# A change to a kernel

A Trainium2 kernel in Tile. Each change is traced through the code before it is run; then its result is given, and at the end why.

## The inputs

From the reference program:

~~~python
D_MODEL = 1024
BATCH = 1
SEQ = 128
DEPTH = 2
DEC_BATCH = 1
DEC_SEQ = 512
PAST_LEN = 256
GRID_W = 64
D_FF = 2816
N_MOD = 9
NORM_EPS = 1e-6
CHUNK = 128
D_SSM = 256
SSM_HEADS = 4
SSM_HEAD_DIM = 64
SSM_STATE = 128
SSM_GROUPS = 2
SSM_CONV = 3
SSM_CONV_CH = D_SSM + 2 * SSM_GROUPS * SSM_STATE
SSM_IN = D_SSM + SSM_CONV_CH + 2 * SSM_HEADS
D_HY = 256
HY_ORDER = 2
HY_CONV = 3
HY_BANDS = 16
HY_EMB = 1 + 2 * HY_BANDS
HY_HIDDEN = 64
HY_FAST_DECAY = 0.3
HY_SLOW_DECAY = 1.5
HY_TARGET = 1e-2
HY_IN = (HY_ORDER + 1) * D_HY
HY_FILT = 2 * HY_ORDER * D_HY
D_RET = 256
RET_HEADS = 4
RET_HEAD_DIM = 64
RET_IN = 4 * D_RET
ATT_HEADS = 4
ATT_KV_HEADS = 2
HEAD_DIM = 64
D_ATT = ATT_HEADS * HEAD_DIM
ATT_IN = D_ATT + 2 * ATT_KV_HEADS * HEAD_DIM
WINDOW = 128
ATT_BLOCK = 128
ROPE_BASE = 10000.0
D_MIX = D_SSM + D_HY + D_RET + D_ATT
D_IN = SSM_IN + HY_IN + RET_IN + ATT_IN
kernel_name = 'hybrid_ssd_hyena_retention_swa_prefix_trunk'
~~~

The reference program's inputs, by name, type and shape:

~~~text
x_prompt: float32 [1, 128, 1024]
x_sample: float32 [1, 512, 1024]
cache_k: float32 [1, 2, 256, 2, 64]
cache_v: float32 [1, 2, 256, 2, 64]
state_ssd: float32 [1, 2, 2, 4, 128, 64]
state_ret: float32 [1, 2, 2, 4, 64, 64]
c: float32 [1, 1024]
c_ctx: float32 [1024]
w_mod: float32 [2, 1024, 9216]
b_mod: float32 [2, 9216]
norm_w: float32 [2, 3, 1024]
ffn_w_in: float32 [2, 2, 1024, 5632]
ffn_w_out: float32 [2, 2, 2816, 1024]
mix_w_in: float32 [2, 1024, 3336]
mix_w_out: float32 [2, 1024, 1024]
ssd_conv_w: float32 [2, 3, 768]
ssd_conv_b: float32 [2, 768]
ssd_dt_bias: float32 [2, 2, 4]
ssd_a_log: float32 [2, 2, 4]
ssd_d: float32 [2, 4]
ssd_norm_w: float32 [2, 256]
hy_conv_w: float32 [2, 3, 768]
hy_conv_b: float32 [2, 768]
hy_w1: float32 [2, 33, 64]
hy_b1: float32 [2, 64]
hy_w2: float32 [2, 64, 64]
hy_b2: float32 [2, 64]
hy_w3: float32 [2, 64, 1024]
hy_freq: float32 [2, 64]
hy_bias: float32 [2, 2, 256]
ret_decay_logit: float32 [2, 2, 4]
ret_gn_w: float32 [2, 256]
attn_q_norm: float32 [2, 64]
attn_k_norm: float32 [2, 64]
attn_sink: float32 [2, 4]
~~~

## The kernel

This version passes the check below. Parts that the changes do not touch are left out, as marked.

~~~python
import math
from contextlib import ExitStack, contextmanager
import numpy as np
import concourse.bass as bass
import concourse.tile as tile
from concourse import mybir
from concourse.masks import make_identity
F32 = mybir.dt.float32
F32R = mybir.dt.float32r
AF = mybir.ActivationFunctionType
ALU = mybir.AluOpType
AX = mybir.AxisListType
PSUM = bass.MemoryType.PSUM
ADD, SUB, MUL, MAX, MIN, POW = ALU.add, ALU.subtract, ALU.mult, ALU.max, ALU.min, ALU.pow
NL = 2
# ... lines 16 to 22 left out
class PCols:
    def __init__(self):
        self.n = 0
        for name, w in (
            ("norm_w", 24), ("b_mod", 72), ("ssd_cw", 18), ("ssd_cb", 6), ("hy_cw", 18), ("hy_cb", 6),
            ("ssd_nw", 2), ("gn_w", 2), ("dt_bias", 1), ("hy_b1", 1), ("hy_b2", 1), ("hy_fr", 1),
            ("a_log", 8), ("d_skip", 4), ("sink", 4), ("dlog", 8), ("dlog2", 4),
        ):
            setattr(self, name, slice(self.n, self.n + w))
            self.n += w
PC = PCols()
# ... lines 34 to 36 left out
class Trunk:
    def __init__(self, ctx, tc, I, O, tap=None):
        self.ctx, self.tc, self.nc, self.I, self.O = ctx, tc, tc.nc, I, O
        self.tap = tap or (lambda name, ap: None)
    def tt(self, out, a, b, op):
        self.nc.vector.tensor_tensor(out, a, b, op=op)
    def ts(self, out, a, s1, op0, s2=None, op1=None):
        if s2 is None:
            self.nc.vector.tensor_scalar(out, a, s1, None, op0=op0)
        else:
            self.nc.vector.tensor_scalar(out, a, s1, s2, op0=op0, op1=op1)
    def stt(self, out, a, s, b, op0, op1):
        self.nc.vector.scalar_tensor_tensor(out, a, s, b, op0=op0, op1=op1)
    def act(self, out, in_, f, **k):
        self.nc.scalar.activation(out, in_, f, **k)
    def acopy(self, out, in_):
        self.nc.scalar.copy(out, in_)
    def ccopy(self, out, in_):
        if CGACT:
            self.acopy(out, in_)
        else:
            self.nc.vector.tensor_copy(out, in_)
# ... lines 59 to 65 stand in the diff
        self.nc.tensor.transpose(out, in_, self.ident[b : b + n, b : b + n])
    def mx(self, *shape):
        t = self.mxp.tile([128, 512], F32, tag="mx", name="mx")
        return self.shaped(t, shape)
    @staticmethod
    def shaped(t, shape):
# ... lines 72 to 75 left out
        elif len(shape) == 3:
            t = t.rearrange("p (a b c) -> p a b c", a=shape[0], b=shape[1])
        elif len(shape) == 4:
            t = t.rearrange("p (a b c d) -> p a b c d", a=shape[0], b=shape[1], c=shape[2])
        return t
    def small(self, shape, tag, bufs=2, dt=F32):
        return self.sp.tile(shape, dt, tag=tag, name=tag, bufs=bufs)
    def rsqrt(self, out, in_, scale):
# ... lines 84 to 86 left out
        self.ts(v[:n, :w], in_, scale, MUL, EPS, ADD)
        self.nc.gpsimd.tensor_tensor(out, v[:n, :w], self.mhalf[:n, :w], op=POW)
    def setup(self):
        tc, nc, ctx, I = self.tc, self.nc, self.ctx, self.I
        pool = lambda name, bufs=1, **k: ctx.enter_context(tc.tile_pool(name=name, bufs=bufs, **k))
        self.cp = cp = pool("const")
        self.sp = pool("small", 2)
        self.wp = pool("w", 3)
        self.ringp = pool("ring", NB)
# ... lines 96 to 98 left out
        self.ident = cp.tile([128, 128], F32, name="ident")
        make_identity(nc, self.ident)
        self.ones = cp.tile([128, 128], F32, name="ones")
# ... lines 102 to 106 left out
        cond = cp.tile([128, 8, 2], F32, name="cond")
# ... lines 108 to 110 left out
        self.act(self.cs[:, :, 0:2], cond, AF.Silu)
        self.par = []
        for li in range(NL):
            t = cp.tile([128, PC.n], F32, name=f"par{li}")
            self.dma(t, I["par"][li])
            self.par.append(t)
        self.xnew()
        self.hw = [[cp.tile([128, 8, 322 if g == 0 else 320], F32R, name=f"h{p}{g}") for g in range(2)] for p in "hl"]
        self.hh, self.hl = ([[self.hw[p][g][:, m, 0:320] for g in range(2)] for m in range(8)] for p in range(2))
        self.mod = [cp.tile([128, 72, 2], F32, name=f"mod{li}") for li in range(NL)]
        self.sc = [cp.tile([128, 3, 8, 2], F32, name=f"sc{li}") for li in range(NL)]
        self.gate = [cp.tile([128, 3, 8, 2], F32, name=f"gate{li}") for li in range(NL)]
    def ring(self, name, n=640, dt=F32):
        return self.ringp.tile([128, n], dt, tag="ring", name=name)
    def xnew(self):
        t = [self.ring(f"x{m}") for m in range(8)]
        self.x = [[t[m][:, 320 * g : 320 * g + 320] for g in range(2)] for m in range(8)]
    def xload(self, src, behind=False):
        for g in range(2):
            for m in range(8):
                i = self.nc.sync.dma_start(out=self.x[m][g], in_=src[m, :, g * 320 : (g + 1) * 320])
                if behind:
                    self.tc.keep_in_program_order(i)
    def xspill(self, li, g):
        if g == 0:
            self.xd = self.drp.tile([8, 128, 640], F32, name=f"xd{li}")
        for m in range(8):
            self.dma(self.xd[m, :, g * 320 : (g + 1) * 320], self.x[m][g])
    def setup_mix(self):
        cp, nc, I = self.cp, self.nc, self.I
        self.tri = cp.tile([128, 2, 128], F32, name="tri")
        self.dma(self.tri, I["tri"])
        self.amask = cp.tile([128, 640], F32, name="amask")
        self.dma(self.amask, I["amask"])
        self.rope = cp.tile([128, 2, 4, 64], F32, name="rope")
# ... lines 146 to 158 stand in the diff
            ps = self.mx(256)
            for kh in range(2):
                raw = pool.tile([128, 1024], F32, tag="wms", name="wms", bufs=WMS)
                self.dma(raw, self.I["wmod"][cb, kh])
                for kt in range(4):
                    self.mm(ps[32 * kt : 32 * kt + 32, :], self.cs[:, kh * 4 + kt, :],
                            raw[:, kt * 256 : (kt + 1) * 256], start=kh == 0, stop=kh == 1)
            row = pool.tile([128, 256], F32, tag="modrow", name="modrow", bufs=2)
            self.acopy(row, ps)
            p2 = self.mx(2, 2)
            for i in range(2):
# ... lines 170 to 191 stand in the diff
                raw = pool.tile([128, 1024], F32, tag="wm", name="wm", bufs=bufs)
                self.dma(raw, self.I["wmodT"][li, mt])
                for st in range(2):
                    junk = pool.tile([128, 1024], mybir.dt.bfloat16, tag="wmj", name="wmj", bufs=1)
                    i = self.modpiece(junk, raw, cb[:, st], self.mod[li][:, mt, st : st + 1])
                    if pin:
                        self.tc.keep_in_program_order(i)
                        if st == 0:
# ... lines 200 to 211 stand in the diff
                self.act(s, self.x[m][g], AF.Square)
# ... lines 213 to 222 stand in the diff
        self.tt(dg, self.ident[:64, :64].unsqueeze(1).to_broadcast([64, 5, 64]),
                rs.unsqueeze(2).to_broadcast([64, 5, 64]), MUL)
        pb = self.mx(320)
        self.mm(pb, self.ones[:64, :], dg.rearrange("p a b -> p (a b)"))
        return pb
    def shifts(self, li, n):
# ... lines 229 to 236 stand in the diff
            for i in range(2):
                for a, b, st in GCOLS[g]:
                    self.stt(t[:, i, a:b], self.x[m + i][g][:, a:b], self.sc[li][:, n, m + i, st : st + 1], pb[:, a:b], MUL, MUL)
            hi = self.hw[0][g][:, m : m + 2, 0:320]
            self.acopy(hi, t)
            self.tt(self.hw[1][g][:, m : m + 2, 0:320], t, hi.bitcast(F32), SUB)
    def wload(self, src, n):
        raw = self.wp.tile([128, 1024], F32, tag="raw", name="raw", bufs=RB)[:, :n]
        self.dma(raw, src)
        hi = self.wp.tile([128, 1024], F32R, tag="hi", name="hi", bufs=WB)[:, :n]
        lo = self.wp.tile([128, 1024], F32R, tag="lo", name="lo", bufs=WB)[:, :n]
        self.acopy(hi, raw)
        self.tt(lo, raw, hi.bitcast(F32), SUB)
        return hi, lo
    def mm3(self, ps, parts):
        last = len(parts) - 1
        for k, (wh, wl, h, l) in enumerate(parts):
            self.mm(ps, wh, h, start=k == 0, stop=False)
            self.mm(ps, wh, l, start=False, stop=False)
            self.mm(ps, wl, h, start=False, stop=k == last)
    def unit(self, w, g, M=128):
        n = 322 if g == 0 else 320
        ps = self.mmp.tile([128, 512], F32, tag="mm", name="mm")[:M, :n]
        hi, lo = w
        self.mm3(ps, [(hi[:, k * M : (k + 1) * M], lo[:, k * M : (k + 1) * M],
                       self.hw[0][g][:, k, :n], self.hw[1][g][:, k, :n]) for k in range(8)])
        return ps
    def accumulate(self, li, n, m, g, ps):
# ... lines 265 to 271 stand in the diff
                self.tc.tile_pool(name="mods", bufs=1, side="right", reuse_waits="tile") as modp:
            mods = self.modulation(todo, modp, bufs=MBUF, pin=PIN) if todo else iter(())
            credit = 0.0
# ... lines 275 to 282 stand in the diff
                        c = slice(320 * g, 320 * g + 320)
                        pg = self.unit(wg, g)
                        if g == 0:
                            cg = mp.tile([128, 2, 2], F32, tag="cg", name="cg", bufs=3)
                            self.ccopy(cg[:, 0], pg[:, 320:322])
                        t = mp.tile([128, 320], F32, tag="sg", name="sg", bufs=3)
                        for a, b, st in GCOLS[g]:
                            self.act(t[:, a:b], pg[:, a:b], AF.Silu, bias=cg[:, 0, st : st + 1])
                        pu = self.unit(wu, g)
# ... lines 292 to 294 left out
                        for a, b, st in GCOLS[g]:
                            self.stt(p[:, a:b], pu[:, a:b], cg[:, 1, st : st + 1], t[:, a:b], ADD, MUL)
                        self.acopy(gh[:, c], p)
                        self.tt(gl[:, c], p, gh[:, c].bitcast(F32), SUB)
                        credit += 2.0 if ci == 0 else rate
                        while credit >= 1.0:
                            next(mods, None)
                            credit -= 1.0
                    G.append([(gh[:, 320 * g : 320 * g + 320], gl[:, 320 * g : 320 * g + 320]) for g in range(2)])
                if ci == len(FFN_CHUNKS) - 1:
                    for _ in mods:
                        pass
                if ci < len(FFN_CHUNKS) - 1:
                    for m in range(8):
                        hi, lo = self.wload(I["ffnoutA"][li, w, m, :, ff * 128 : (ff + nk) * 128], nk * 128)
                        for g in range(2):
                            ps = self.mmp.tile([128, 512], F32, tag="mm", name="mm")[:, :320]
# ... lines 312 to 314 left out
                        next(mods, None)
                else:
                    ws = [self.wload(I["ffnoutB"][li, w, b], 1024) for b in range(3)]
# ... lines 318 to 321 left out
                            ps = self.mmp.tile([128, 512], F32, tag="mm", name="mm")[:, :320]
# ... lines 323 to 346 left out
    def load_tables(self, pool, names=("fe", "fo", "ie")):
        I = self.I
# ... lines 349 to 356 left out
    def filters(self, layers):
        nc, I = self.nc, self.I
        out = {}
        with self.tc.tile_pool(name="filt", bufs=1, reuse_waits="tile") as p:
# ... lines 361 to 371 left out
            for li in layers:
                pm = self.par[li]
# ... lines 374 to 377 left out
                for L, f0 in ((512, 128), (128, 0)):
# ... lines 379 to 389 left out
                    for o in range(2):
# ... lines 391 to 408 left out
                        if L == 512:
                            for c in range(2):
                                for kt in range(2):
# ... lines 412 to 420 left out
                                    if c == 0:
                                        self.stt(kout[:, 1], ps[:, 1], -1.0 / 512, ev, MUL, ADD)
                                    else:
                                        self.stt(kout[:, 1], ps[:, 1], 1.0 / 512, ev, MUL, SUB)
                                    for hc in range(2):
                                        self.dma(ks[o, hc, :, c, :, kt], kout[:, :, hc * 128 : hc * 128 + 128])
                        else:
                            ps = self.mx(2, 256)
                            for c in range(2):
                                self.mm(ps[:, c], tab["c"][:, c], S[c][:, 0])
                            kco = p.tile([128, 2, 256], F32, tag="kout", name="kco")
                            self.act(kco, ps, AF.Copy, scale=1.0 / 128)
                            self.dma(kc[o], kco)
        return out
    def evacuate(self, ps, g, out, cg, func=AF.Identity):
        if g == 0:
            self.ccopy(cg, ps[:, 320:322])
        for a, b, st in GCOLS[g]:
            self.act(out(320 * g + a, 320 * g + b), ps[:, a:b], func, bias=cg[:, st : st + 1])
    def mix_unit(self, li, i, func=AF.Identity):
        w = self.wload(self.I["mixin"][li, i], 1024)
        u = self.ring(f"u{i}", 644)
# ... lines 443 to 446 left out
    def conv_unit(self, li, i, cw, cb, ncw, silu):
        pm = self.par[li]
        w = self.wload(self.I["mixin"][li, i], 1024)
        pad = self.ring("pad", 644)
        for z in (0, 129, 642):
            self.nc.gpsimd.memset(pad[:, z : z + 1], 0.0)
        cg = self.small([128, 2], "ucg", 4)
        for g in range(2):
            self.evacuate(self.unit(w, g), g, lambda a, b: pad[:, a + 1 + (a >= 128) : b + 1 + (a >= 128)], cg)
# ... lines 456 to 462 stand in the diff
            self.act(o, o, AF.Silu)
        return u
    def hyena(self, li, U, ks, kc):
        nc = self.nc
        Y = U[2]
        with self.tc.tile_pool(name="hy", bufs=1, side=SIDES["hy"], reuse_waits="tile") as p:
            tab = self.load_tables(p)
            for o in range(2):
# ... lines 471 to 474 left out
                self.acopy(vt, pt.rearrange("p a b -> p (a b)"))
                kk = p.tile([128, 2, 256], F32, tag="V0", name="ckk")
                self.dma(kk, kc[o])
                pf = self.mx(2, 256)
                for c in range(2):
                    self.mm(pf[:, c], tab["c"][:, c], vt)
# ... lines 481 to 483 left out
                self.tt(y[:, 0], t[:, 0], t[:, 1], SUB)
# ... lines 485 to 488 left out
                for h in range(2):
                    for c in range(2):
                        self.mm(pi[:, h], y[:, c, h * 128 : h * 128 + 128], tab["c"][:, 2 + c], start=c == 0, stop=c == 1)
# ... lines 492 to 494 left out
            for o in range(2):
                for h in range(2):
# ... lines 497 to 534 left out
                    py = self.mx(2, 256)
# ... lines 536 to 543 left out
        sm = lambda tag: self.small([128, 40], tag, bufs=1)[:, :w]
# ... lines 545 to 557 left out
    def ssd(self, li, UZ, UX, UB, UC, dtw):
        nc, I, O, pm = self.nc, self.I, self.O, self.par[li]
        Y = UZ
        with self.tc.tile_pool(name="ssd", bufs=1, side=SIDES["ssd"], reuse_waits="tile") as p:
# ... lines 562 to 574 left out
            la = sm([128, 5, 8], "la")
# ... lines 576 to 580 left out
            ex = sm([128, 3, 5, 8], "ex")
# ... lines 582 to 587 left out
            ec, tail, dec = ex[:, 0], ex[:, 1], ex[:, 2]
# ... lines 589 to 601 left out
            INC = []
# ... lines 603 to 630 left out
            before = lambda c, d: S0 if c == (1, 4)[d] else INC[c + (-1, 1)[d]]
# ... lines 632 to 637 left out
            def out1(c):
# ... lines 639 to 642 left out
                EE = []
# ... lines 644 to 656 left out
                M = EE[0]
# ... lines 658 to 661 left out
                py = self.mx(256)
# ... lines 663 to 670 left out
                if c > 0:
                    pn = self.mx(2, 2, 2, 64)
# ... lines 673 to 686 left out
                sq = sm([128, 256], "yt", 2)
                ss = self.small([128, 1], "ssd_ss")
                self.act(sq, y, AF.Square, accum_out=ss)
# ... lines 690 to 692 left out
            def out2(c, y, rr):
                self.ts(y, y, rr, MUL)
# ... lines 695 to 697 left out
                for h in range(2):
                    self.act(Y[h][:, 128 * c : 128 * c + 128], pt[:, h], AF.Copy, scale=pm[:, PC.ssd_nw][:, h : h + 1])
# ... lines 700 to 706 left out
    def retention(self, li, UQ, UK, UV, UG):
        nc, I, O, pm = self.nc, self.I, self.O, self.par[li]
        Y = UG
        with self.tc.tile_pool(name="ret", bufs=1, side=SIDES["ret"], reuse_waits="tile") as p:
            sm = lambda shape, name, bufs=1: p.tile(shape, F32, tag=name, name=name, bufs=bufs)
            la = sm([128, 12], "la")
            self.softplus(la, pm[:, PC.dlog.start : PC.dlog2.stop], 12, neg=True)
            self.ts(la, la, -1.0, MUL)
            D = sm([128, 4, 128], "D")
            for h in range(4):
                vt = sm([128, 2, 128], "vt", 2)
                t = [vt[:, d] for d in range(2)]
                for d in range(2):
# ... lines 720 to 731 stand in the diff
                    self.dma(S0[:, pr, d], I["state_ret"][li, d, 2 * pr : 2 * pr + 2].rearrange("h n q -> (h n) q"))
            KV, INC = [], []
            for c in range(5):
                o = 128 * c
                pt = self.mx(4, 128)
                for j, u in enumerate((UK[0], UK[1], UV[0], UV[1])):
                    self.tr(pt[:, j], u[:, o : o + 128])
                kv = sm([128, 256], f"kv{c}")
                self.acopy(kv, pt[:, 0:2].rearrange("p a b -> p (a b)"))
                KV.append(kv)
# ... lines 742 to 748 stand in the diff
                for h in range(4):
                    self.mm(pi[64 * (h % 2) : 64 * (h % 2) + 64, h // 2], kv[:, 64 * h : 64 * h + 64],
                            vt[:, h].rearrange("p d q -> p (d q)"))
                inc = sm([128, 2, 2, 64], f"inc{c}")
                self.acopy(inc.rearrange("p r d q -> p r (d q)"), pi)
                INC.append(inc)
            for d in range(2):
                for pr in range(2):
                    self.dma(O["nret"][li, d, 2 * pr : 2 * pr + 2].rearrange("h n q -> (h n) q"), INC[0][:, pr, d])
            before = lambda c, d: S0 if c == (1, 4)[d] else INC[c + (-1, 1)[d]]
# ... lines 759 to 765 stand in the diff
                M = sm([128, 2, 2, 128], "M", 2)
                Dv = D.rearrange("p (r e) t -> p r e t", e=2)
                for e in range(2):
                    pS = self.mx(2, 128)
# ... lines 770 to 799 stand in the diff
                nc.vector.tensor_reduce(vs, sq, AX.X, ADD)
                rr = self.small([128, 4], "rrr", 3)
                self.rsqrt(rr, vs, 1.0 / 64)
                return y, rr
            def out2(c, y, rr):
                o = 128 * c
                self.tt(y, y, rr.unsqueeze(2).to_broadcast([128, 4, 64]), MUL)
# ... lines 807 to 810 left out
                for h in range(2):
                    self.stt(Y[h][:, o : o + 128], pt[:, h], pm[:, PC.gn_w][:, h : h + 1], UG[h][:, o : o + 128], MUL, MUL)
# ... lines 813 to 819 left out
    def attention(self, li, UQ, UK, UV):
        nc, I, O, pm = self.nc, self.I, self.O, self.par[li]
        Y = UQ
        with self.tc.tile_pool(name="att", bufs=1, side=SIDES["att"], reuse_waits="tile") as p:
            sm = lambda shape, name, bufs=1: p.tile(shape, F32, tag=name, name=name, bufs=bufs)
            ckT = sm([128, 256], "ckT")
            self.dma(ckT, I["ckT"][li])
            cv = sm([128, 2, 128], "cv")
            self.dma(cv, I["cv"][li])
            nrow = sm([128, 6, 64], "nrow")
            self.dma(nrow, I["nrow"][li])
            kT, QK = UK, {}
            def prepare(c):
# ... lines 833 to 838 left out
                sq = sm([128, 6, 64], "sq", 3)
# ... lines 840 to 872 left out
            def scores(c):
                o = 128 * c
                if c == 0:
                    blocks = [(1, 0)]
                else:
                    blocks = ([(0, c - 1)] if c > 1 else []) + [(1, c), (2, -1), (3, -2)] + ([(4, c + 1)] if c < 4 else [])
# ... lines 879 to 883 left out
                sc = [sm([128, 640], "sc", SCB) for h in range(4)]
                for h in range(4):
                    kv = h // 2
                    rows = slice(64 * kv, 64 * kv + 64)
# ... lines 888 to 917 left out
            def values(c, sc, sums, blocks):
# ... lines 919 to 921 left out
                n1 = min(nb, 4)
# ... lines 923 to 962 left out
    def mix(self, li, kern, after_group):
        I = self.I
# ... lines 965 to 971 left out
        for name in ORDER:
            if name == "ssd":
                UZ = [self.mix_unit(li, 6 + h, AF.Silu) for h in range(2)]
                sc = [self.conv_unit(li, 8 + j, PC.ssd_cw, PC.ssd_cb, j, True) for j in range(6)]
# ... lines 976 to 1002 left out
        for part, ks in enumerate(MPARTS[:-1]):
# ... lines 1004 to 1007 left out
            for b in range(8 // per):
                hi, lo = self.wload(I[f"mixout{part}"][li, b], per * nk * 128)
                for m in range(per):
                    for g in range(2):
                        ps = self.mmp.tile([128, 512], F32, tag="mm", name="mm")[:, :320]
# ... lines 1013 to 1017 left out
        with self.tmp():
            ws = [self.wload(I[f"mixout{len(MPARTS) - 1}"][li, b], 1024) for b in range(2)]
            for g in range(2):
                for m in range(8):
                    if g and m == NPOS:
                        next(done, None)
                    ps = self.mmp.tile([128, 512], F32, tag="mm", name="mm")[:, :320]
                    parts = []
                    for k in range(2):
                        b, j = divmod(m * 2 + k, 8)
# ... lines 1028 to 1031 left out
                if g:
                    next(done, None)
                done = after_group(g)
                next(done, None)
            next(done, None)
    def store(self, g):
        for m in range(8):
            self.dma(self.O["yT"][m, :, g * 320 : (g + 1) * 320], self.x[m][g])
# ... lines 1040 to 1059 stand in the diff
                [(1, i) for i in range(TSPLIT[1], TSPLIT[2])], [(1, i) for i in range(TSPLIT[2], 9)]]
        for li in range(NL):
            def n1(g):
                if g == 0:
                    self.shifts(li, 1)
                yield from self.norm(li, 1, g)
                self.xspill(li, g)
            def n2(g):
                if g == 0:
                    self.shifts(li, 2)
                yield from self.norm(li, 2, g)
            def n3(g):
                if li + 1 < NL:
                    if g == 0:
                        self.shifts(li + 1, 0)
                    yield from self.norm(li + 1, 0, g)
# ... lines 1076 to 1082 stand in the diff
            self.mix(li, kern, n2)
            for m in range(8):
                for g in range(2):
                    self.tap(f"x2_{li}_{m}_{g}", self.x[m][g])
            if li + 1 < NL:
                if FPOS[1] == 0:
                    kern.update(self.filters([li + 1]))
            self.ffn(li, 1, todo[2 * li + 1], RATES[2 * li + 1], n3)
ORDER = ("ssd", "att", "ret")
# ... lines 1092 to 1098 left out
NXB = 2
CGACT = True
MBUF = 2
NPOS = 8
TSPLIT = 8, 3, 8
# ... lines 1104 to 1113 stand in the diff
    a = {k: np.asarray(v) for k, v in inp.items()}
    f = np.float32
    c = np.ascontiguousarray
    r = {}
    x = np.concatenate([a["x_prompt"][0], a["x_sample"][0]], axis=0)
    r["xT"] = c(x.T.reshape(8, 128, 640))
    cond = np.stack([a["c_ctx"], a["c"][0]], axis=0)
    r["cond"] = c(cond.reshape(2, 8, 128).transpose(2, 1, 0))
# ... lines 1122 to 1127 stand in the diff
    w = a["ffn_w_out"].reshape(NL, 2, 22, 128, 8, 128).transpose(0, 1, 4, 3, 2, 5)
    r["ffnoutA"] = c(w[:, :, :, :, :KMAIN].reshape(NL, 2, 8, 128, KMAIN * 128))
    w = w[:, :, :, :, KMAIN:].transpose(0, 1, 2, 4, 3, 5).reshape(NL, 2, 3, 8, 128, 128)
    r["ffnoutB"] = c(w.transpose(0, 1, 2, 4, 3, 5).reshape(NL, 2, 3, 128, 1024))
    o1, o2, o3 = 1032, 1800, 2824
# ... lines 1133 to 1135 left out
    w = a["mix_w_in"][:, :, cols].reshape(NL, 8, 128, 26, 128)
    r["mixin"] = c(w.transpose(0, 3, 2, 1, 4).reshape(NL, 26, 128, 1024))
    w = a["mix_w_in"][:, :, 1024:1032].reshape(NL, 8, 128, 8)
    r["mixdt"] = c(w.transpose(0, 2, 1, 3).reshape(NL, 128, 64))
    first = {"ssd": 0, "ret": 512, "att": 768}
    rows = np.concatenate([np.arange(256, 512)] + [np.arange(first[n], first[n] + 256) for n in ORDER])
    w = a["mix_w_out"][:, rows, :].reshape(NL, 8, 128, 8, 128)
    for part, ks in enumerate(MPARTS):
        n = len(ks) * max(1, 8 // len(ks))
        v = w[:, list(ks)].transpose(0, 3, 1, 2, 4).reshape(NL, -1, n, 128, 128)
        r[f"mixout{part}"] = c(v.transpose(0, 1, 3, 2, 4).reshape(NL, -1, 128, n * 128))
    par = np.zeros((NL, 128, PC.n), f)
    fp = lambda v: v.reshape(NL, -1, 128).transpose(0, 2, 1)
    par[:, :, PC.norm_w] = fp(a["norm_w"])
    par[:, :, PC.b_mod] = fp(a["b_mod"])
    par[:, :, PC.ssd_cw] = a["ssd_conv_w"].reshape(NL, 3, 6, 128).transpose(0, 3, 2, 1).reshape(NL, 128, 18)
    par[:, :, PC.ssd_cb] = fp(a["ssd_conv_b"])
    par[:, :, PC.hy_cw] = a["hy_conv_w"].reshape(NL, 3, 6, 128).transpose(0, 3, 2, 1).reshape(NL, 128, 18)
    par[:, :, PC.hy_cb] = fp(a["hy_conv_b"])
    par[:, :, PC.ssd_nw] = fp(a["ssd_norm_w"])
    par[:, :, PC.gn_w] = fp(a["ret_gn_w"])
    par[:, :8, PC.dt_bias] = a["ssd_dt_bias"].reshape(NL, 8, 1)
    par[:, :64, PC.hy_b1] = a["hy_b1"][:, :, None]
    par[:, :64, PC.hy_b2] = a["hy_b2"][:, :, None]
    par[:, :64, PC.hy_fr] = a["hy_freq"][:, :, None]
    par[:, :, PC.a_log] = a["ssd_a_log"].reshape(NL, 1, 8)
    par[:, :, PC.d_skip] = a["ssd_d"][:, None, :]
    par[:, :, PC.sink] = a["attn_sink"][:, None, :]
    dl = a["ret_decay_logit"]
    par[:, :, PC.dlog] = dl.reshape(NL, 1, 8)
    d2 = dl.transpose(0, 2, 1).reshape(NL, 2, 2, 2)
    par[:, :64, PC.dlog2] = d2[:, :, 0].reshape(NL, 1, 4)
    par[:, 64:, PC.dlog2] = d2[:, :, 1].reshape(NL, 1, 4)
    r["par"] = par
    nrow = np.concatenate([np.broadcast_to(a["attn_q_norm"][:, None, :], (NL, 4, 64)),
                           np.broadcast_to(a["attn_k_norm"][:, None, :], (NL, 2, 64))], axis=1)
    r["nrow"] = c(np.broadcast_to(nrow[:, None], (NL, 128, 6, 64)))
    r["ckT"] = c(a["cache_k"][0].reshape(NL, 256, 128).transpose(0, 2, 1))
    r["cv"] = c(a["cache_v"][0].reshape(NL, 2, 128, 128).transpose(0, 2, 1, 3))
# ... lines 1175 to 1179 left out
    w3[:, :, :64] = a["hy_w3"].reshape(NL, 64, 2, 2, 256).transpose(0, 3, 1, 2, 4)
    w3[:, :, 64, 0] = a["hy_bias"]
    r["hy_w3"] = w3.reshape(NL, 2, 65, 512)
# ... lines 1183 to 1188 left out
    up = (i[:, None] <= i[None, :]).astype(f)
    r["tri"] = c(np.stack([up, up.T], axis=1))
    left = np.where(i[None, :] >= i[:, None], 0, NEG).astype(f)
    right = np.where(i[None, :] <= i[:, None], 0, NEG).astype(f)
    z = np.zeros((128, 128), f)
# ... lines 1194 to 1200 stand in the diff
    for hf, pos in ((0, t // 64), (1, t % 64)):
        ang = (pos.astype(f)[:, None] * inv[None, :]).astype(f).astype(np.float64)
        rope[0, :, hf, 0] = rope[0, :, hf, 1] = np.cos(ang)
        rope[1, :, hf, 0] = -np.sin(ang)
        rope[1, :, hf, 1] = np.sin(ang)
    r["rope"] = c(rope.reshape(2, 4, 128, 64).transpose(2, 0, 1, 3))
    k = 2 * np.arange(256) + 1
    s = np.arange(256)
    for name, tok in (("fe", 2 * s), ("fo", 2 * s + 1)):
        ang = np.pi / 1024 * ((tok[:, None] * k[None, :]) % 2048)
        m = np.stack([np.cos(ang), np.sin(ang)], axis=0).astype(f)
        r["tab_" + name] = c(m.reshape(2, 2, 128, 256).transpose(2, 0, 1, 3))
        if name == "fe":
            r["tab_ie"] = c(m.transpose(0, 2, 1).reshape(2, 2, 128, 256).transpose(2, 0, 1, 3))
    ang = np.pi / 256 * ((i[:, None] * (2 * i + 1)[None, :]) % 512)
    m = [np.cos(ang), np.sin(ang)]
    r["tab_c"] = c(np.stack(m + [q.T for q in m], axis=1).astype(f))
# ... lines 1218 to 1220 left out
    for L in (128, 512):
        pos = np.arange(L, dtype=f)
        tt_ = (pos / f(L - 1)).astype(f)
        ang = ((f(2.0 * math.pi / L) * pos[:, None]).astype(f) * bands[None, :]).astype(f)
        feats.append(np.concatenate([tt_[:, None], np.cos(ang.astype(np.float64)), -np.sin(ang.astype(np.float64))], axis=1).astype(f))
        wins.append(np.exp((-tt_[:, None] * deltas[None, :]).astype(f).astype(np.float64)).astype(f))
    r["feats"] = c(np.concatenate(feats, axis=0).T)
    ws = wins[1].reshape(256, 2, 256).transpose(1, 0, 2).reshape(4, 128, 256)
    r["win"] = c(np.stack(list(ws) + [wins[0]], axis=1))
# ... lines 1230 to 1234 left out
def build(tc, I, O, tap=None):
    with ExitStack() as ctx:
        Trunk(ctx, tc, I, O, tap).run()
def kernel(**inputs):
# ... lines 1239 to 1242 left out
    I = {k: nc.dram_tensor(f"in_{k}", v.shape, mybir.dt.from_np(v.dtype), kind="ExternalInput").ap()
         for k, v in arrays.items()}
    O = {k: nc.dram_tensor(f"out_{k}", s, F32, kind="ExternalOutput").ap() for k, s in OUTS.items()}
# ... lines 1246 to 1253 left out
~~~

## The check

Each version is built for the chip and then run in the instruction-level simulator with its race detector on. The run must end, and the outputs must be finite and agree with the reference within bounds. A version can fail by a data race, a semaphore race, a deadlock, NaN or inf, wrong values, a read of memory that it has not written, or a refusal by the build. The simulator fills memory that was never written with NaN and refuses most reads of bytes that still belong to an earlier tile. Tile gives a tile its slot at its first write; tiles of one tag take their slots in the order in which the code first writes them, while other ready work may be reordered; a deadlock over slots is found when the kernel is built.

## Change 1, to the kernel above

~~~diff
--- before.py
+++ after.py
@@ -59,7 +59,7 @@
     def dma(self, out, in_):
         self.nc.sync.dma_start(out=out, in_=in_)
     def mm(self, out, lhsT, rhs, start=True, stop=True):
-        self.nc.tensor.matmul(out, lhsT=lhsT, rhs=rhs, start=start, stop=stop)
+        return self.nc.tensor.matmul(out, lhsT=lhsT, rhs=rhs, start=start, stop=stop)
     def tr(self, out, in_):
         n = in_.shape[0]
         b = in_.base_partition()
@@ -146,13 +146,15 @@
         self.dma(self.rope, I["rope"])
         self.lag = cp.tile([128, 2, 128], F32, name="lag")
         self.dma(self.lag, I["lag"])
-        self.ramp = cp.tile([128, 4], F32, name="ramp")
+        self.ramp = cp.tile([128, 2], F32, name="ramp")
         self.dma(self.ramp, I["ramp"])
+        self.rampT = cp.tile([128, 2, 128], F32, name="rampT")
+        self.dma(self.rampT, I["rampT"])
     @contextmanager
     def tmp(self):
         with self.tc.tile_pool(name="tmp", bufs=2, side="right", reuse_waits="tile") as self.tp:
             yield
-    def modulation_start(self, li, idx, pool, blocks=range(4), finish=True):
+    def modulation_start(self, li, idx, pool, blocks=range(4)):
         pm = self.par[li]
         for cb in blocks:
             cb += 4 * idx
@@ -170,22 +172,31 @@
                 self.mm(p2[:, i, :], row[:, i * 128 : (i + 1) * 128], self.sel)
             b = pm[:, PC.b_mod][:, 2 * cb : 2 * cb + 2]
             self.tt(self.mod[li][:, 2 * cb : 2 * cb + 2, :], p2, b.unsqueeze(2).to_broadcast([128, 2, 2]), ADD)
-        if finish:
-            self.mod_finish(li, idx)
-    def mod_finish(self, li, idx):
+            self.mod_finish(li, idx, 2 * cb - 8 * idx, 2)
+    def mod_finish(self, li, idx, first, count):
         pm = self.par[li]
-        m = self.mod[li][:, 8 * idx : 8 * idx + 8, :]
+        m = self.mod[li][:, 8 * idx + first : 8 * idx + first + count, :]
         n, what = divmod(idx, 3)
         if what == 1:
-            nw = pm[:, PC.norm_w][:, 8 * n : 8 * n + 8].unsqueeze(2).to_broadcast([128, 8, 2])
-            self.stt(self.sc[li][:, n], m, 1.0, nw, ADD, MUL)
+            nw = pm[:, PC.norm_w][:, 8 * n + first : 8 * n + first + count].unsqueeze(2).to_broadcast([128, count, 2])
+            self.stt(self.sc[li][:, n, first : first + count], m, 1.0, nw, ADD, MUL)
         elif what == 2:
-            self.ts(self.gate[li][:, n], m, 1.0 if n == 1 else 0.5, MUL)
-    def modulation(self, todo, pool, tiles=range(8), bufs=2, pin=False):
+            self.ts(self.gate[li][:, n, first : first + count], m, 1.0 if n == 1 else 0.5, MUL)
+    def condb_start(self, pool):
+        cb = pool.tile([128, 2, 1024], F32, name="condb", bufs=1)
+        for j in range(4):
+            row = self.ring("condrow")[:1, :512]
+            self.dma(row, self.I["condr"][j : j + 1])
+            ps = self.mx(512)
+            self.mm(ps, self.ones[0:1, :], row)
+            self.act(cb[:, j // 2, 512 * (j % 2) : 512 * (j % 2) + 512], ps, AF.Silu)
+        return cb
+    def modulation(self, todo, pool, tiles=range(8), bufs=2, pin=False, cb=None):
         nc = self.nc
-        cb = pool.tile([128, 2, 1024], F32, name="condb", bufs=1)
-        self.dma(cb, self.I["condb"])
-        self.act(cb, cb, AF.Silu)
+        if cb is None:
+            cb = pool.tile([128, 2, 1024], F32, name="condb", bufs=1)
+            self.dma(cb, self.I["condb"])
+            self.act(cb, cb, AF.Silu)
         for li, idx in todo:
             for mt in tiles:
                 mt += 8 * idx
@@ -200,12 +211,14 @@
                             yield
                 self.tt(self.mod[li][:, mt], self.mod[li][:, mt],
                         self.par[li][:, PC.b_mod][:, mt : mt + 1].to_broadcast([128, 2]), ADD)
-                if mt == 8 * idx + 7:
-                    self.mod_finish(li, idx)
+                if idx % 3 == 1:
+                    self.mod_finish(li, idx, mt - 8 * idx, 1)
+                elif mt == 8 * idx + 7:
+                    self.mod_finish(li, idx, 0, 8)
                 yield
     def modpiece(self, junk, raw, cb, out):
         return self.nc.vector.tensor_tensor_reduce(junk, raw, cb, 1.0, 0.0, op0=MUL, op1=ADD, accum_out=out)
-    def norm_stats(self, g):
+    def norm_stats(self, g, adder, pin):
         s = self.tp.tile([128, 320], F32, tag="nsum", name="nsum", bufs=2)
         for m in range(8):
             if m == 0:
@@ -213,10 +226,12 @@
             else:
                 sq = self.tp.tile([128, 320], F32, tag="nt", name="nsq", bufs=2)
                 self.act(sq, self.x[m][g], AF.Square)
-                (self.nc.gpsimd if POOLADD else self.nc.vector).tensor_tensor(s, s, sq, op=ADD)
+                adder.tensor_tensor(s, s, sq, op=ADD)
         ps = self.mx(8)
         for j in range(5):
-            self.mm(ps[:64, j : j + 1], s[:, 64 * j : 64 * j + 64], self.ones[:, 0:1])
+            i = self.mm(ps[:64, j : j + 1], s[:, 64 * j : 64 * j + 64], self.ones[:, 0:1])
+            if pin:
+                self.tc.keep_in_program_order(i)
         rs = self.small([64, 5], "nrs")
         self.rsqrt(rs, ps[:64, 0:5], 1.0 / 1024)
         dg = self.tp.tile([64, 5, 64], F32, tag="ndg", name="ndg", bufs=1)
@@ -229,8 +244,8 @@
         sh = self.mod[li][:, 24 * n : 24 * n + 8, :]
         self.acopy(self.hw[0][0][:, :, 320:322], sh)
         self.tt(self.hw[1][0][:, :, 320:322], sh, self.hw[0][0][:, :, 320:322].bitcast(F32), SUB)
-    def norm(self, li, n, g):
-        pb = self.norm_stats(g)
+    def norm(self, li, n, g, adder=None, pin=False):
+        pb = self.norm_stats(g, adder or self.nc.gpsimd, pin)
         yield
         for m in range(0, 8, 2):
             t = self.tp.tile([128, 2, 320], F32, tag="nx", name="nx", bufs=NXB)
@@ -265,7 +280,7 @@
         for a, b, st in GCOLS[g]:
             xs = self.x[m][g][:, a:b]
             self.stt(xs, ps[:, a:b], self.gate[li][:, n, m, st : st + 1], xs, MUL, ADD)
-    def ffn(self, li, w, todo, rate, after_group):
+    def ffn(self, li, w, todo, rate, after_group, ahead=()):
         I, n = self.I, 2 * w
         ff = 0
         with self.tc.tile_pool(name="ffn", bufs=2, side="right", reuse_waits="tile") as mp, self.tmp(), \
@@ -275,8 +290,8 @@
             for ci, nk in enumerate(FFN_CHUNKS):
                 G = []
                 for f in range(ff, ff + nk):
-                    wg = self.wload(I["ffnin"][li, w, 2 * f], 1024)
-                    wu = self.wload(I["ffnin"][li, w, 2 * f + 1], 1024)
+                    wg, wu = (ahead[i] if 2 * f + i < len(ahead) else self.wload(I["ffnin"][li, w, 2 * f + i], 1024)
+                              for i in range(2))
                     gh = self.ring("gh", 640, F32R)
                     gl = self.ring("gl", 640, F32R)
                     for g in range(2):
@@ -456,7 +471,10 @@
         W = lambda k: pm[:, cw][:, 3 * ncw + k : 3 * ncw + k + 1]
         u = self.ring(f"u{i}", 644)
         o = u[:, 0:641]
-        self.ts(o, pad[:, 1:642], W(1), MUL, pm[:, cb][:, ncw : ncw + 1], ADD)
+        if ncw < CACT[silu]:
+            self.act(o, pad[:, 1:642], AF.Identity, scale=W(1), bias=pm[:, cb][:, ncw : ncw + 1])
+        else:
+            self.ts(o, pad[:, 1:642], W(1), MUL, pm[:, cb][:, ncw : ncw + 1], ADD)
         self.stt(o, pad[:, 0:641], W(0), o, MUL, ADD)
         self.stt(o, pad[:, 2:643], W(2), o, MUL, ADD)
         if silu:
@@ -720,12 +738,16 @@
                     self.act(t[d], self.lag[:, d], AF.Exp, scale=la[:, 4 * d + h : 4 * d + h + 1])
                     self.stt(t[d], t[d], 0.125, self.tri[:, d], MUL, MUL)
                 self.tt(D[:, h], t[0], t[1], ADD)
-            ex = sm([128, 5, 4], "ex")
-            for k in range(4):
-                self.ts(ex[:, k], la[:, 4 * (k % 2) : 4 * (k % 2) + 4], self.ramp[:, k : k + 1], MUL)
-            self.ts(ex[:, 4], la[:, 8:12], 128.0, MUL)
+            EC = sm([128, 2, 2, 128], "EC")
+            for pr in range(2):
+                for d in range(2):
+                    self.act(EC[:, pr, d], self.rampT[:, d], AF.Exp, scale=la[:, 8 + 2 * pr + d : 9 + 2 * pr + d])
+            ex = sm([128, 3, 4], "ex")
+            for k in range(2):
+                self.ts(ex[:, k], la[:, 4 * k : 4 * k + 4], self.ramp[:, k : k + 1], MUL)
+            self.ts(ex[:, 2], la[:, 8:12], 128.0, MUL)
             self.act(ex, ex, AF.Exp)
-            self.ts(ex[:, 2:4], ex[:, 2:4], 0.125, MUL)
+            self.ts(ex[:, 0:2], ex[:, 0:2], 0.125, MUL)
             S0 = sm([128, 2, 2, 64], "st0")
             for d in range(2):
                 for pr in range(2):
@@ -742,7 +764,7 @@
                 vt = sm([128, 4, 2, 64], "vt", 2)
                 for d in range(2):
                     self.tt(vt[:, :, d], pt[:, 2:4].rearrange("p r (e q) -> p (r e) q", e=2),
-                            ex[:, 2 + d].unsqueeze(2).to_broadcast([128, 4, 64]), MUL)
+                            ex[:, d].unsqueeze(2).to_broadcast([128, 4, 64]), MUL)
                 for j in range(2):
                     self.acopy(UV[j][:, o : o + 128], pt[:, 2 + j])
                 pi = self.mx(2, 128)
@@ -759,7 +781,7 @@
             for c in range(1, 4):
                 for d, cc in ((0, c), (1, 5 - c)):
                     for pr in range(2):
-                        self.stt(INC[cc][:, pr, d], before(cc, d)[:, pr, d], ex[:, 4, 2 * pr + d : 2 * pr + d + 1],
+                        self.stt(INC[cc][:, pr, d], before(cc, d)[:, pr, d], ex[:, 2, 2 * pr + d : 2 * pr + d + 1],
                                  INC[cc][:, pr, d], MUL, ADD)
             def out1(c):
                 o = 128 * c
@@ -770,30 +792,23 @@
                     for pr in range(2):
                         self.mm(pS[:, pr], UK[pr][64 * e : 64 * e + 64, o : o + 128], UQ[pr][64 * e : 64 * e + 64, o : o + 128])
                     self.tt(M[:, :, e], pS, Dv[:, :, e], MUL)
-                t = sm([128, 2, 2, 2, 64], "t", 2)
                 if c > 0:
-                    for e in range(2):
-                        pn = self.mx(2, 2, 64)
-                        for pr in range(2):
-                            for d in range(2):
-                                self.mm(pn[:, pr, d], UQ[pr][64 * e : 64 * e + 64, o : o + 128],
-                                        before(c, d)[64 * e : 64 * e + 64, pr, d])
-                        for d in range(2):
-                            ec = ex[:, d].rearrange("p (r e) -> p r e", e=2)[:, :, e]
-                            self.tt(t[:, d, :, e], pn[:, :, d], ec.unsqueeze(2).to_broadcast([128, 2, 64]), MUL)
+                    qs = sm([128, 2, 2, 128], "qs", 2)
+                    for pr in range(2):
+                        self.tt(qs[:, pr], UQ[pr][:, o : o + 128].unsqueeze(1).to_broadcast([128, 2, 128]), EC[:, pr], MUL)
                 py = self.mx(4, 64)
                 for h in range(4):
-                    self.mm(py[:, h], M[:, h // 2, h % 2], UV[h // 2][:, o + 64 * (h % 2) : o + 64 * (h % 2) + 64])
+                    pr, e = divmod(h, 2)
+                    rows = slice(64 * e, 64 * e + 64)
+                    self.mm(py[:, h], M[:, pr, e], UV[pr][:, o + 64 * e : o + 64 * e + 64], stop=c == 0)
+                    if c > 0:
+                        for d in range(2):
+                            self.mm(py[:, h], qs[rows, pr, d], before(c, d)[rows, pr, d], start=False, stop=d == 1)
                 y = sm([128, 4, 64], "y", 3)
-                if c > 0:
-                    self.tt(y, py, t[:, 0].rearrange("p r e q -> p (r e) q"), ADD)
-                    self.tt(y, y, t[:, 1].rearrange("p r e q -> p (r e) q"), ADD)
-                else:
-                    self.acopy(y, py)
                 mu = self.small([128, 4], "rmu")
-                nc.vector.tensor_reduce(mu, y, AX.X, ADD)
+                nc.vector.tensor_reduce(mu, py, AX.X, ADD)
                 self.ts(mu, mu, 1.0 / 64, MUL)
-                self.tt(y, y, mu.unsqueeze(2).to_broadcast([128, 4, 64]), SUB)
+                self.tt(y, py, mu.unsqueeze(2).to_broadcast([128, 4, 64]), SUB)
                 sq = sm([128, 4, 64], "vt", 2)
                 self.act(sq, y, AF.Square)
                 vs = self.small([128, 4], "rvs")
@@ -1040,20 +1055,29 @@
     def run(self):
         self.setup()
         with self.tc.tile_pool(name="start", bufs=2, side="right", reuse_waits="tile") as p, self.tmp():
-            late = self.modulation([(0, 1)], p, tiles=range(2, 8), bufs=3)
-            self.modulation_start(0, 1, p, range(1), False)
-            for b in range(4):
-                next(late, None)
-                self.modulation_start(0, 0, p, range(b, b + 1), b == 3)
-                if b == 1:
-                    self.xload(self.I["xT"])
-                next(late, None)
-            for _ in late:
+            nc = self.nc
+            cb = self.condb_start(p)
+            self.xload(self.I["xT"])
+            norms = [self.norm(0, 0, g, nc.vector, True) for g in range(2)]
+            scale = self.modulation([(0, 1)], p, tiles=range(2 * SCPE, 8), bufs=SMB, cb=cb)
+            shift = self.modulation([(0, 0)], p, tiles=range(2 * SPE, 8), bufs=SMB, cb=cb)
+            for b in range(SCPE):
+                self.modulation_start(0, 1, p, range(b, b + 1))
+                next(scale)
+                next(scale)
+                if b == 0:
+                    next(norms[0])
+                    next(norms[1])
+            for _ in scale:
+                pass
+            self.modulation_start(0, 0, p, range(0, 1))
+            next(norms[0], None)
+            self.modulation_start(0, 0, p, range(1, SPE))
+            for _ in shift:
                 pass
             self.shifts(0, 0)
-            for g in range(2):
-                for _ in self.norm(0, 0, g):
-                    pass
+            ahead = [self.wload(self.I["ffnin"][0, 0, i], 1024) for i in range(2)]
+            next(norms[1], None)
         kern = self.filters([0]) if FPOS[0] == 0 else {}
         self.setup_mix()
         todo = [[(0, i) for i in range(2, TSPLIT[0])], [(0, i) for i in range(TSPLIT[0], 9)] + [(1, i) for i in range(TSPLIT[1])],
@@ -1076,7 +1100,7 @@
                 else:
                     self.store(g)
                     yield
-            self.ffn(li, 0, todo[2 * li], RATES[2 * li], n1)
+            self.ffn(li, 0, todo[2 * li], RATES[2 * li], n1, () if li else ahead)
             for m in range(8):
                 for g in range(2):
                     self.tap(f"x1_{li}_{m}_{g}", self.x[m][g])
@@ -1104,10 +1128,13 @@
 RATES = 1.5, 1.0, 1.0, 1.0
 PIN = True
 WB = 3
-POOLADD = True
 EACT = 1
 RB = 2
-WMS = 4
+WMS = 6
+SMB = 4
+SPE = 4
+CACT = 0, 0
+SCPE = 2
 SCB = 8
 NB = 22
 def prepare(inp):
@@ -1122,6 +1149,7 @@
     w = a["w_mod"][0, :, :2048]
     r["wmod"] = c(w.reshape(2, 4, 128, 8, 256).transpose(3, 0, 2, 1, 4).reshape(8, 2, 128, 1024))
     r["wmodT"] = c(a["w_mod"].transpose(0, 2, 1).reshape(NL, 72, 128, 1024))
+    r["condr"] = cond.reshape(4, 512)
     r["condb"] = c(np.broadcast_to(cond[None], (128, 2, 1024)))
     w = a["ffn_w_in"].reshape(NL, 2, 8, 128, 2, 22, 128)
     r["ffnin"] = c(w.transpose(0, 1, 5, 4, 3, 2, 6).reshape(NL, 2, 44, 128, 1024))
@@ -1194,7 +1222,8 @@
     r["amask"] = c(np.concatenate([left, z, z, z, right], axis=1))
     d = (i[None, :] - i[:, None]).astype(f)
     r["lag"] = c(np.stack([np.maximum(d, 0), np.maximum(-d, 0)], axis=1))
-    r["ramp"] = c(np.stack([i + 1, 128 - i, 127 - i, i], axis=1).astype(f))
+    r["ramp"] = c(np.stack([127 - i, i], axis=1).astype(f))
+    r["rampT"] = c(np.broadcast_to(np.stack([i + 1, 128 - i], axis=0).astype(f), (128, 2, 128)))
     inv = (f(10000.0) ** (-np.arange(16, dtype=f) / f(16))).astype(f)
     t = np.arange(512)
     rope = np.zeros((2, 512, 2, 2, 16), f)
~~~

### Trace

1. Hunks in order.
- `mm` returns the instruction.
- `ramp` shrinks to [128,2]; new const `rampT` [128,2,128].
- `modulation_start` finishes per block; `mod_finish` takes `first, count`; new `condb_start` (ring tag, mx tag, `condb`); `modulation` accepts `cb`.
- `modulation` finishes scale columns one at a time.
- `norm_stats`/`norm` take `adder`, `pin`.
- `ffn` takes preloaded weights `ahead` (tags raw, hi, lo).
- `conv_unit`: optional ScalarE path under `CACT`.
- Retention: new `EC` [128,2,2,128], `ex` becomes [128,3,4], indices follow.
- Retention `out1`: `pn` and `t` removed; `qs` added; carried-state matmuls accumulate into `py`; reduce and subtract read `py`.
- `run`: start phase reordered, both norms opened early.
- Constants WMS=6, SMB=4, SPE=4, SCPE=2, CACT=(0,0); host arrays `condr`, `ramp`, `rampT`.

2. `mod_finish` indices. In `modulation_start`, `cb += 4*idx`, so `2*cb - 8*idx` is 2b. For idx=1, b=0: cb=4, first=0, columns 8:10. b=1: first=2, columns 10:12. `scale` has `tiles=range(4,8)`: mt=12..15, first=4..7, count 1. All of `sc[0][:,0,0:8]` is written. For idx=0, blocks 0 then 1..3 cover mod columns 0..7; `shift` has `range(8,8)` and with `cb` given emits nothing. `shifts(0,0)` follows all four blocks. For later idx%3==1, each finish follows its bias add. Coverage is complete.

3. `condb_start`. `cond` on the host is [2,1024]; `reshape(4,512)` row j is state j//2, half j%2, matching `cb[:, j//2, 512*(j%2):...]`. The matmul has K=1, lhsT `ones[0:1,:]` [1,128], rhs [1,512] at partition 0, output 512 fp32: one bank. Silu reads PSUM on ScalarE, legal. `ring("condrow")` tiles are written first, read by one matmul each and released; with NB=22 and eight x tiles there are free slots.

4. Generator order in `run`. `scale` with pin False yields once per mt: four yields, four `next(scale)` calls over b=0,1, so no StopIteration escapes; the closing `for` ends it. `next(norms[g])` runs `norm_stats` after `xload`, so x is written first. The second `next(norms[0], None)` runs the whole rest of the norm, after all of `sc[0][:,0]` was written in step 2's order. `norms[1]` is finished inside `self.tmp()`, so `self.tp` is still the open pool.

5. Do the two held `pb` tiles starve the mx tag? pb0 and pb1 are live from b=0. `modulation_start` then takes `ps`, released after `acopy(row, ps)`, and `p2`, whose matmul reads `row`, not `ps`. One free slot suffices, so three slots are needed; pb0's readers need `sc` from block b=1, which makes the third slot necessary. The lines creating `mxp` (96 to 98) are left out, so the count cannot be formed. The retention loop that fills `INC` needs only `pt` then `pi`. This stays an open, unproven risk. Tags `nsum` (bufs 2) and `ndg` (bufs 1) release after their matmuls: dg0 is freed by the pb0 matmul before dg1 needs it.

6. `ahead`. Two hi and two lo tiles out of WB=3 are held until the first `unit` calls of `ffn(0,0)`. Between lie `filters` and `setup_mix`, whose printed lines call no `wload`. In `ffn`, f=0 takes `ahead[0]`, `ahead[1]`; f=1 has 2f+i=2,3, not below 2, and loads. The third slot serves `wg` of f=1, and the next waits for f=0's release, which depends only on `hw`. No cycle appears. `CACT[silu]` is 0 for both values, so the VectorE path stays. Space in "start": wms 6×4 KiB and wm 4×4 KiB grow by 12 KiB; the total cannot be formed.

7. Retention values. New `ramp` = [127−i, i] equals old columns 2,3, with `la[:,4k:4k+4]` as the old k%2, scaled 0.125: `vt` is unchanged. `ex[:,2]` equals old `ex[:,4]`. `EC[p,pr,d,t] = exp(rampT[d,t]·la[p, 8+2pr+d])`; `dlog2` holds for partitions 0-63 head 2pr and for 64-127 head 2pr+1, index 2pr+d as the state update uses it. `rampT` = [t+1, 128−t] along the free axis is the old per-token ramp. So `qs[rows,pr,d]ᵀ @ state` equals the old `ec·pn`. `qs` is written for both pr before the matmuls. The arithmetic agrees.

8. Written-bits in `py` [128,4,64], 256 fp32, one bank. For c=1: h=0 start=True clears the bank's bits, writes columns 0:64; two start=False matmuls add there. h=1 start=True clears the bits again, but h=0's group is closed and data remain. Groups run in program order and never interleave. For c=0, `stop=True` on the single matmul. The Trainium skill, "PSUM — Partial Sum Buffer", says first_mm clears bits and not data, so the sums hold.

9. Row tiles in `py`. Is any pair of writes into this bank from different row tiles? Matmul sequence for c=1, all outputs on partitions 0-127 of one bank:
- h=0: K=128 full; then K=64 with `rows`=0:64, twice.
- h=1: K=128 full; then K=64 with `rows`=64:128, twice.
- h=2: full; rows 0:64 twice. h=3: full; rows 64:128 twice.
The Trainium skill, "TensorE: Matmul & The Clock Gate", states that the row tile follows the operands' start partition and that matmuls in distinct row groups run concurrently. So tile (0,0) and tile (64,0) of the 64-row mode both write this bank and the same quadrants. The PSUM page states that different row tiles may not access one bank at once, that software must synchronise them, and that this raises a collision.

10. What orders them? The old code allocated `pn = self.mx(2, 2, 64)` inside `for e in range(2)`, one bank per row tile, as `pS` still does. That separation is removed. Tile gives two TensorE instructions within one tile queue order only, and no semaphore wait stands between h=0's last matmul and h=1's K=64 matmuls. A full-array matmul lies between them in the queue. Matmuls start and end in program order, but the fill of one overlaps the drain of the previous; whether an intervening 64-column full matmul separates the two row tiles the Trainium skill does not say. A further pair is directly adjacent: the full matmul into `py[:,1]` followed by the row-64 matmul accumulating on the same columns, with a different row position. Nothing printed closes this; the writes are unordered by any semaphore from c=1 of layer 0.

11. Readers of `py`. `tensor_reduce(mu, py)` and `tt(y, py, mu)` are both VectorE, one PSUM input each, legal; the removed `acopy(y, py)` leaves no ScalarE access. `y` is first written by the subtract. Tile waits on the matmuls.

12. Weighing. Indices, values and written-bits close in steps 2 to 8 and 11. Step 5's slot count and step 6's space would be met first, at build, but rest on unseen lines. The fault shown by printed lines is step 9-10: row tiles 0 and 64 write one PSUM bank with only queue order, on every chunk c≥1. The forecast is a PSUM bank conflict reported as a data race; the chance of a pass rests on the intervening full-array matmul counting as separation.

Verdict before the run: it fails with a data race (chance of passing: 36 in 100).

### Result

The version failed with a data race.

~~~text
PsumBankConflict: PSUM bank conflict (core 0): PE WRITE(mx_8957) and the earlier PE WRITE(mx_8957) both use PSUM bank 7, partitions 0-31, and nothing orders them: the earlier instruction is PE instruction #5256 and engine PE is only synchronized with PE instructions through #5253. PSUM collision: two Tensor Engine matmuls from different row tiles (stationary operands at SBUF partitions 0 and 64, tiling mode 64x128) write the same PSUM bank quadrant (partitions 0-127 and 0-127) without ordering. The PE array runs different row tiles of one tiling mode concurrently; on trn2 this is NRT error 1004 (PSUM_COLLISION) at 4 or more fp32 columns per matmul and silently wrong sums at 1-2 columns.
Prior Instruction I-8960 :  PE Matmult out=[dt.float32@mx_8957_set:[[512, 128], [1, 64]]] in=[dt.float32@inc2_8862_set+64:[[256, 64], [1, 64]], dt.float32@qs_8954_set+128:[[512, 64], [1, 128]]] start_tensor_calc=False stop_tensor_calc=True tile_size=(64, 128) tile_position=(0, 0) 
Current Instruction I-8962 :  PE Matmult out=[dt.float32@mx_8957_set+64:[[512, 128], [1, 64]]] in=[dt.float32@st0_8802_set+16384:[[256, 64], [1, 64]], dt.float32@qs_8954_set+32768:[[512, 64], [1, 128]]] start_tensor_calc=False stop_tensor_calc=False tile_size=(64, 128) tile_position=(64, 0) 
~~~

## Trying a fix

Steps 9 and 10 found this: I-8960 is h=0's last `qs` matmul at row position 0, I-8962 is h=1's first at row position 64, both into mx_8957. Each row tile needs its own bank, as `pS` has.

~~~diff
--- before.py
+++ after.py
@@ -797,17 +797,21 @@
                     for pr in range(2):
                         self.tt(qs[:, pr], UQ[pr][:, o : o + 128].unsqueeze(1).to_broadcast([128, 2, 128]), EC[:, pr], MUL)
-                py = self.mx(4, 64)
+                py = [self.mx(2, 64) for e in range(2)]
                 for h in range(4):
                     pr, e = divmod(h, 2)
                     rows = slice(64 * e, 64 * e + 64)
-                    self.mm(py[:, h], M[:, pr, e], UV[pr][:, o + 64 * e : o + 64 * e + 64], stop=c == 0)
+                    self.mm(py[e][:, pr], M[:, pr, e], UV[pr][:, o + 64 * e : o + 64 * e + 64], stop=c == 0)
                     if c > 0:
                         for d in range(2):
-                            self.mm(py[:, h], qs[rows, pr, d], before(c, d)[rows, pr, d], start=False, stop=d == 1)
+                            self.mm(py[e][:, pr], qs[rows, pr, d], before(c, d)[rows, pr, d], start=False, stop=d == 1)
                 y = sm([128, 4, 64], "y", 3)
                 mu = self.small([128, 4], "rmu")
-                nc.vector.tensor_reduce(mu, py, AX.X, ADD)
+                mv = mu.rearrange("p (r e) -> p r e", e=2)
+                yv = y.rearrange("p (r e) q -> p r e q", e=2)
+                for e in range(2):
+                    nc.vector.tensor_reduce(mv[:, :, e], py[e], AX.X, ADD)
                 self.ts(mu, mu, 1.0 / 64, MUL)
-                self.tt(y, py, mu.unsqueeze(2).to_broadcast([128, 4, 64]), SUB)
+                for e in range(2):
+                    self.tt(yv[:, :, e], py[e], mv[:, :, e].unsqueeze(2).to_broadcast([128, 2, 64]), SUB)
                 sq = sm([128, 4, 64], "vt", 2)
                 self.act(sq, y, AF.Square)
~~~

Each bank now sees full-array matmuls and one 64-row tile only; the message did not flag the full matmul between the two named writes. Head 2*pr+e maps to `py[e][:, pr]`, `mv` and `yv` alike, so values hold. The new risks are two `mx` slots live together, though the start phase already needed three and built, and strided `mu` output of the reduce. A later fault that the stop at this message hid, as in layer 1, weighs most. Chance of passing: 86 in 100.

The patched version passed the check.

The run confirms that one PSUM tile per row tile closes the fault, and that `qs`, `EC` and the strided `mu` give values within bounds; the patched version was not run on a chip. The patch cures the fault by giving each row tile its own bank, so the two row tiles need no wait between them. It gives up the single `py` bank: two `mx` slots are live, and one reduce and one subtract become two each. The printed lines show no other place to mend, since `pS` is already split by `e`.

## Why change 1 failed

The rule that decides the case is in the Trainium skill, "PSUM — Partial Sum Buffer": different row tiles of one tiling mode must not write one bank and quadrant unless software synchronises them. Disjoint columns do not exempt them. Before the change, `pn` was allocated inside `for e in range(2)`, one tile per row tile, and `py` received only full-array matmuls.

On a chip, overlapping 64-column writes would raise error 1004; whether the intervening matmul prevents the overlap is not run.

The trace in hindsight. Steps 9 and 10 decided it, and they hold for the two row tiles at 0 and 64. The result settles step 10's doubt for the checker only: the intervening full-array matmul does not count as ordering between the two row tiles. Step 10's "further pair", a full matmul followed by a row-64 matmul on the same columns, was not reported, and the patched version keeps that pair and passed. The message speaks of different row tiles of one tiling mode, and a 128-row and a 64-row matmul are not of one mode. Step 5 (slot count) and step 6 (space total, and `filters` calling no `wload`) rested on left-out lines; both versions built, so neither stood in the way. Step 7's arithmetic, the `qs` values included, is borne out by the patched version, whose outputs agree with the reference within bounds.

To carry over. When a change puts matmuls that contract over fewer than 128 rows into a shared PSUM tile, list the start partition of each matmul's operands; different row tiles of one tiling mode, such as those at 0 and 64 here, that write one bank and quadrant need separate PSUM tiles, or a wait or an explicit drain between them. Disjoint columns do not separate them, and the checker does not accept a full-array matmul between them as ordering.
